# A change to a kernel

A Trainium2 kernel in raw Bass. Each change is traced through the code before it is run; then its result is given, and at the end why.

## The inputs

From the reference program:

~~~python
D_MODEL = 2048
BATCH = 1
SEQ = 256
DEPTH = 1
CHUNK = 64
MEM_LEN = 256
FOX_HEADS = 8
FOX_HEAD_DIM = 128
FOX_WIDTH = FOX_HEADS * FOX_HEAD_DIM
LRU_WIDTH = 1024
LRU_BLOCKS = 8
LRU_BLOCK_DIM = LRU_WIDTH // LRU_BLOCKS
LRU_CONV = 4
LRU_C = 8.0
MEM_HEADS = 4
MEM_HEAD_DIM = 256
MEM_WIDTH = MEM_HEADS * MEM_HEAD_DIM
N_BRANCH = 3
BRANCH_WIDTH = 1024
FFN_HIDDEN = 5632
FFN_CONV = 3
Q_BLOCK = 128
EPS = 1e-6
IN_COLS = 3 * FOX_WIDTH + FOX_HEADS + 2 * LRU_WIDTH + MEM_WIDTH + N_BRANCH * D_MODEL
kernel_name = 'fox_rglru_mem_gated_hybrid'
_drawn_inputs = setup_inputs
def setup_inputs(seed: int = 0) -> dict:
    key = jax.random.key(seed)
    ks = jax.random.split(key, 26)
    L = DEPTH
    f32 = jnp.float32
    def nrm(k, shape, fan_in):
        return jax.random.normal(k, shape, f32) * (fan_in ** -0.5)
    def gain(k, shape):
        return 1.0 + 0.02 * jax.random.normal(k, shape, f32)
    def bias(k, shape):
        return 0.01 * jax.random.normal(k, shape, f32)
    a_c = jax.random.uniform(ks[13], (L, LRU_WIDTH), f32, minval=0.9, maxval=0.999)
    sig = a_c ** (1.0 / LRU_C)
    lru_lambda = jnp.log(sig) - jnp.log1p(-sig)
    return {
        'x': jax.random.normal(ks[0], (BATCH, SEQ, D_MODEL), f32),
        'mem': jax.random.normal(ks[1], (BATCH, MEM_LEN, D_MODEL), f32),
        'g_mix': gain(ks[2], (L, D_MODEL)),
        'w_in': nrm(ks[3], (L, D_MODEL, IN_COLS), D_MODEL),
        'b_f': jax.random.uniform(ks[4], (L, FOX_HEADS), f32, minval=1.0, maxval=6.0),
        'g_q_fox': gain(ks[5], (L, FOX_HEAD_DIM)),
        'g_k_fox': gain(ks[6], (L, FOX_HEAD_DIM)),
        'w_lru_conv': nrm(ks[7], (L, LRU_CONV, LRU_WIDTH), LRU_CONV),
        'b_lru_conv': bias(ks[8], (L, LRU_WIDTH)),
        'w_rg_a': nrm(ks[9], (L, LRU_BLOCKS, LRU_BLOCK_DIM, LRU_BLOCK_DIM), LRU_BLOCK_DIM),
        'b_rg_a': bias(ks[10], (L, LRU_BLOCKS, LRU_BLOCK_DIM)),
        'w_rg_x': nrm(ks[11], (L, LRU_BLOCKS, LRU_BLOCK_DIM, LRU_BLOCK_DIM), LRU_BLOCK_DIM),
        'b_rg_x': bias(ks[12], (L, LRU_BLOCKS, LRU_BLOCK_DIM)),
        'lru_lambda': lru_lambda,
        'g_mem': gain(ks[14], (L, D_MODEL)),
        'w_mem_kv': nrm(ks[15], (L, D_MODEL, 2 * MEM_WIDTH), D_MODEL),
        'g_q_mem': gain(ks[16], (L, MEM_HEAD_DIM)),
        'g_k_mem': gain(ks[17], (L, MEM_HEAD_DIM)),
        'b_gate': bias(ks[18], (L, N_BRANCH, D_MODEL)),
        'w_branch': nrm(ks[19], (L, N_BRANCH, BRANCH_WIDTH, D_MODEL), BRANCH_WIDTH),
        'w_out': nrm(ks[20], (L, D_MODEL, D_MODEL), D_MODEL),
        'g_ffn': gain(ks[21], (L, D_MODEL)),
        'w_ffn_up': nrm(ks[22], (L, D_MODEL, 2 * FFN_HIDDEN), D_MODEL),
        'w_ffn_conv': nrm(ks[23], (L, FFN_CONV, 2 * FFN_HIDDEN), FFN_CONV),
        'b_ffn_conv': bias(ks[24], (L, 2 * FFN_HIDDEN)),
        'w_ffn_down': nrm(ks[25], (L, FFN_HIDDEN, D_MODEL), FFN_HIDDEN),
    }
def setup_inputs(seed=0):
    import zlib
    import numpy as np
    out = dict(_drawn_inputs(seed))
    spreads = {}
    factors = {'g_mix': 6.025,
     'g_q_fox': 8.0,
     'g_k_fox': 8.0,
     'b_lru_conv': 4.009,
     'b_rg_a': 50.786,
     'b_rg_x': 40.59,
     'g_mem': 8.0,
     'g_q_mem': 8.0,
     'g_k_mem': 8.0,
     'b_gate': 31.368,
     'g_ffn': 12.454,
     'b_ffn_conv': 25.305}
    for name, (base, spread) in spreads.items():
        noise = np.random.default_rng([zlib.crc32(name.encode()), seed]).standard_normal(out[name].shape)
        drawn = base * np.exp(spread * noise) if base else spread * noise
        out[name] = jnp.asarray(drawn.astype(out[name].dtype))
    for name, factor in factors.items():
        out[name] = (out[name] * factor).astype(out[name].dtype)
    return out
~~~

## The kernel

This version passes the check below. Parts that the changes do not touch are left out, as marked.

~~~python
from contextlib import ExitStack
import numpy as np
import concourse.bass as bass
from concourse import mybir
ALU = mybir.AluOpType
ACT = mybir.ActivationFunctionType
F32 = mybir.dt.float32
F32R = mybir.dt.float32r
AX_X = mybir.AxisListType.X
P = 128
T = 256
D = 2048
KT = D // P
BW = 1024
BT = BW // P
FFN = 5632
FT = FFN // P
EPS = 1e-6
UK, UC = 4, 256
SLOTS = 4
# ... lines 21 to 23 left out
CW = P + T
COL_Q, COL_K, COL_V, COL_FF = 0, BW, 2 * BW, 3 * BW
COL_LX = 3 * BW + 8
COL_LG, COL_MQ, COL_GATE = COL_LX + BW, COL_LX + 2 * BW, COL_LX + 3 * BW
PHASES = [("mv", 1, 2, 8, 512), ("mk", 1, 2, 8, 512), ("mq", 1, 2, 8, 512), ("lru", 4, 2, 4, 256), ("v", 1, 2, 8, 512),
# ... lines 29 to 35 stand in the diff
GROUPS = []
_u = 0
for _name, _n, _ng, _per, _ in PHASES:
    U0[_name], G0[_name] = _u, len(GROUPS)
    for _i in range(_n):
# ... lines 41 to 43 left out
U_ALL = _u
# ... lines 45 to 60 left out
NORMED = [("mk", 0), ("mk", 1), ("mq", 0), ("mq", 1), ("kq", 0), ("kq", 1), ("kq", 2), ("kq", 3)]
# ... lines 62 to 83 left out
    BASE[_k] = dict(_sum)
    for _e in _sum:
        _sum[_e] += _n * LEN[_k][_e]
SIDE_ALL = dict(_sum)
def side_count(kind, m, engine, step):
# ... lines 89 to 95 stand in the diff
        TOP = 212856
        def sb(name, shape, offset, dt=F32):
            return nc.alloc_sbuf_tensor_at(name, shape, dt, offset=SB0 + int(offset))
        def sem(name):
            return ctx.enter_context(nc.semaphore(name))
        W = sb("W", [P, SLOTS, UK, 2, UC], 0, F32R)
        raw = sb("raw", [P, SLOTS, UK, UC], 32 * KB)
        def wide_before(g):
# ... lines 104 to 109 stand in the diff
        merged = sb("merged", [P, KT, 2, T], M0, F32R)
        first_area = sb("mem_raw", [P, 24 * T], 94 * KB)
        mem_raw = first_area[:, 2 * T:18 * T].rearrange("p (k t) -> p k t", t=T)
        first_raw = [first_area[:, 16 * T:20 * T], first_area[:, 20 * T:24 * T], first_area[:, 0:4 * T]]
        unit_halves = [[first_area[:, o * T:(o + 2) * T].rearrange("p (k c) -> p k c", k=2) for o in offsets]
# ... lines 115 to 140 left out
        dec = {n: sb(f"dec_{n}", [8, T], G_0 + (12 + j) * KB) for j, n in enumerate(["z", "e", "u", "r"])}
        dec_l = sb("dec_l", [8, T], T0 + 2 * KB + 512)
        c_rows = nc.dram_tensor("c_rows", (8, T), F32, kind="Internal").ap()
        c_all = sb("c_all", [P, 8, T], 96 * KB)
        key_bias = sb("key_bias", [P, 8, CW], G_0)
# ... lines 146 to 153 stand in the diff
        up_c = {w: sb(f"up_c{w}", [P, 2, T], 184 * KB + 4160 + w * 2048) for w in range(2)}
        low = sb("low", [P, 2, 2, T], T0 + 6 * KB)
        next_free = [202 * KB]
        def const_sb(name, shape):
            t = sb(name, shape, next_free[0])
            next_free[0] += -(-4 * int(np.prod(shape[1:])) // 32) * 32
            return t
        par_sb = const_sb("par_sb", [P, N_PAR])
        ident = const_sb("ident", [P, P])
        rows_sel = const_sb("rows_sel", [P, 10])
        mask = const_sb("mask", [P, CW])
        ones = const_sb("ones", [P, P])
# ... lines 166 to 169 left out
        rstd_tok = const_sb("rstd_tok", [P, 2])
        head_ss = const_sb("head_ss", [P, 2, 4])
        head_rms = const_sb("head_rms", [P, 2, 4])
        mem_eps = const_sb("mem_eps", [P, 2])
        gk_s = const_sb("gk_s", [P, 1])
# ... lines 175 to 180 stand in the diff
        psM = ctx.enter_context(nc.psum_tensor("psM", [P, 4, 512], F32))
        raw_full = [sem(f"raw_full{s}") for s in range(SLOTS)]
        first_copied, first_hi, first_lo = sem("first_copied"), sem("first_hi"), sem("first_lo")
        first_in = [sem(f"first_in{c}") for c in range(3)]
        hi_done, lo_done = sem("hi_done"), sem("lo_done")
        pe_units = sem("pe_units")
        low_copied, evac_done = sem("low_copied"), sem("evac_done")
        side = {e: sem(f"side_{e}") for e in ("pe", "act", "dve", "pool")}
        mem_in = [sem(f"mem_in{c}") for c in range(4)]
        x_in = [sem(f"x_in{c}") for c in range(4)]
        gain_in, par_in, const_in, ff_in, rg_in = sem("gain_in"), sem("par_in"), sem("const_in"), sem("ff_in"), sem("rg_in")
        setup, ones_set, sum_step = sem("setup"), sem("ones_set"), {n: sem(f"sum_step_{n}") for n in ("mem", "x")}
        act_warm = sem("act_warm")
        sq_done = {n: sem(f"sq_done_{n}") for n in ("mem", "x")}
        summed = {n: sem(f"summed_{n}") for n in ("mem", "x")}
        mem_ss, mem_eps_set, mem_root, mem_rstd = sem("mem_ss"), sem("mem_eps_set"), sem("mem_root"), sem("mem_rstd")
        head_squares, head_root, head_inverse, turned, turned_out = \
            sem("head_squares"), sem("head_root"), sem("head_inverse"), sem("turned"), sem("turned_out")
        ss_done, rstd_done = sem("ss_done"), sem("rstd_done")
        x_scaled = sem("x_scaled")
        memX_hi, memX_lo, xX_hi, xX_lo = sem("memX_hi"), sem("memX_lo"), sem("xX_hi"), sem("xX_lo")
        ff_hi, ff_lo = sem("ff_hi"), sem("ff_lo")
        lam_act, lam_dve = sem("lam_act"), sem("lam_dve")
        c_out, c_in = sem("c_out"), sem("c_in")
# ... lines 205 to 219 stand in the diff
            return ap.bitcast(F32)
        QUARTER0, QUARTER_UNITS = U0["gate0"], U0["gate1"] - U0["gate0"]
        QUARTER_GROUPS = G0["gate1"] - G0["gate0"]
        quarter_groups = {last + 4 - QUARTER0: (ph[:-1], i, w, g - G0["gate0"])
# ... lines 224 to 226 left out
        def _(sp):
            def load(u):
                if u >= 2 + SLOTS:
                    sp.wait_ge(lo_done, u - 3)
                sp.dma_start(raw[:, u % SLOTS], w_units[u].rearrange("p (k c) -> p k c", k=UK)).then_inc(raw_full[u % SLOTS], 16)
            for c in range(3):
                sp.dma_start(first_raw[c], first_data[:, c]).then_inc(first_in[c], 16)
            def mem_tiles(c):
                sp.dma_start(mem_raw[:, 4 * c - 2:4 * c + 2], memT[:, 4 * c:4 * c + 4]).then_inc(mem_in[c], 16)
# ... lines 236 to 244 left out
            sp.dma_start(par_sb[:, KT:], par[:, KT:]).then_inc(par_in, 16)
            for c in range(4):
                load(8 + c)
                if c == 3:
                    sp.wait_ge(lo_done, 2)
                sp.dma_start(xs[:, 4 * c:4 * c + 4], xT[:, 4 * c:4 * c + 4]).then_inc(x_in[c], 16)
            sp.dma_start(rows_sel[:], shapes_const[:, P + CW:]).then_inc(const_in, 16)
            sp.dma_start(ident[:], shapes_const[:, 0:P]).then_inc(const_in, 16)
            sp.dma_start(mask[:], shapes_const[:, P:P + CW]).then_inc(const_in, 16)
            sp.dma_start(ff_raw[:], w_ff).then_inc(ff_in, 16)
            with sp.Fori(3, U_ALL // SLOTS) as i:
                for s in range(SLOTS):
# ... lines 257 to 265 stand in the diff
            def mm(*a, **kw):
                return nc.tensor.matmul(*a, skip_group_check=True, **kw)
            def group(phase, i, w, operand, hooks, per=4, coef=8, ready=None,
                      before=(0, 0)):
                b = 2 * (w % 2)
                g = G0[phase] + w
                if i is not None or g >= 2:
                    pe.wait_ge(evac_done, at(g - 1, i, NG[phase]) + before[1])
                last = per * UK - 1
                for n in range(per):
                    u = U0[phase] + per * w + n
                    s = u % SLOTS
                    pe.wait_ge(lo_done, at(u + 1, i, coef) + before[0])
                    if ready is not None:
                        ready(n)
                    for k in range(UK):
                        kt = n * UK + k
                        x_hl = operand(kt)
                        halves = [slice(t * P, t * P + P) for t in range(2)]
                        for t, ts in enumerate(halves):
                            mm(psG[:, b + t, :], W[:, s, k, 0, ts], x_hl, start=kt == 0, stop=False)
                        for t, ts in enumerate(halves):
                            ins = mm(psG[:, b + t, T:], W[:, s, k, 1, ts], x_hl[:, 0], start=False, stop=kt == last)
                    ins.then_inc(pe_units, 1)
                    if per * w + n in hooks:
                        hooks[per * w + n]()
            def wide_unit(u, n, per, b, operand):
                s = u % SLOTS
                for k in range(2):
                    kt = 2 * n + k
                    x_hl = operand(kt)
                    for x_part, w_part in ((0, 0), (0, 1), (1, 0)):
                        if u < 2 and x_part == 0:
# ... lines 299 to 301 left out
                            else:
                                pe.wait_ge(first_lo if k == 0 else lo_done, u + 1)
                        if x_part == 1 and operand is m_op and u < 16:
                            pe.wait_ge(memX_lo, kt + 1)
                        for t in range(2):
# ... lines 307 to 316 stand in the diff
                        ready(n)
                    wide_unit(u, n, per, 2 * (w % 2), operand)
                    if n in hooks:
                        hooks[n]()
# ... lines 321 to 326 left out
            def turn(j, **banks_free):
                def hook():
                    if j == 0:
                        pe.wait_ge(const_in, 48)
                        pe.wait_ge(root_done, 1)
                    else:
                        pe.wait_ge(turned_out, j)
                    side_waits(**banks_free)
                    pe.wait_ge(evac_done, NORM_GROUP[j] + 1)
                    for d in range(4):
                        for t in range(2):
                            o = d % 2 * T + t * P
                            ins = nc.tensor.transpose(psM[:, d // 2, o:o + P], normed[:, t, d * P:(d + 1) * P], ident[:])
                    ins.then_inc(turned, 1)
                return hook
            def attention_hooks(kind, m):
                A = att[kind]
# ... lines 344 to 369 left out
                                    ins = nc.tensor.transpose(psM[:, h, o:o + P], A["S"][:, h, qt, kt * P:kt * P + P], ident[:])
# ... lines 371 to 428 left out
            def plain(phase, i, hooks, operand=x_op, **kw):
                for w in range(2):
                    group(phase, i, w, operand, hooks, **kw)
# ... lines 432 to 447 left out
            def quarter(q, first_gate):
# ... lines 449 to 453 left out
                with pe.Fori(0, 3) as n:
                    for w in range(2):
                        group("branch0", n, w,
                              lambda kt: Y[:, bass.ds(n, 1), kt].rearrange("p a h t -> p (a h) t"),
                              {}, per=2, coef=4, before=before)
# ... lines 459 to 478 stand in the diff
            starts = {"normed": [last + 1 for last in (GROUPS[g][3] for g in NORM_GROUP)],
                      "mem": [U0["mq"] + 8 * (m + 1) for m in range(2)],
                      "lru": [U0["lru"] + 8 * (m + 1) for m in range(4)],
                      "decay": [U0["v"] + 8],
# ... lines 483 to 490 left out
        def _(act):
            def split(u, i=None, coef=8):
                s = u % SLOTS
                act.wait_ge(raw_full[s], at(16 * (u // SLOTS + (0 if s < 2 else 1)), i, 16 * coef // SLOTS))
                if u >= SLOTS:
                    act.wait_ge(pe_units, at(u - 3, i, coef))
                nc.scalar.activation(W[:, s, :, 0], raw[:, s], ACT.Copy).then_inc(hi_done, 1)
            def copy_low(g, last, i=None, coef=8, groups=2):
                act.wait_ge(pe_units, at(last + 1, i, coef))
                if g >= 2:
                    act.wait_ge(evac_done, at(g - 1, i, groups))
                b = 2 * (g % 2)
                nc.scalar.activation(low[:, g % 2], psG[:, b:b + 2, T:], ACT.Copy).then_inc(low_copied, 1)
# ... lines 504 to 509 left out
            def norm_squares(kind, j):
                g = NORM_GROUP[j]
                phase, w = NORMED[j]
# ... lines 513 to 516 left out
                for t in range(2):
                    for h in range(heads):
                        ins = nc.scalar.activation(squared[:, t, h * d:(h + 1) * d], psG[:, 2 * (w % 2) + t, h * d:(h + 1) * d], ACT.Square,
                                                   accum_out=head_ss[:, t, h:h + 1])
# ... lines 521 to 532 left out
            def turned_copied(kind, j):
                phase, w = NORMED[j]
                act.wait_ge(turned, j + 1)
                src = psM[:, 0:2, :].rearrange("p h (d t) -> p h d t", d=2)
# ... lines 537 to 539 left out
                else:
                    dst = att["mem"]["qT" if phase == "mq" else "kT"][:, 4 * w:4 * w + 4].rearrange("p (h d) t -> p h d t", d=2)
                    for d in range(2):
                        ins = nc.scalar.activation(dst[:, :, d], src[:, :, d], ACT.Copy,
                                                   scale=p1("g_qm", d) if phase == "mq" else gkm_s[:, d:d + 1])
                ins.then_inc(turned_out, 1)
            def exp(kind, m):
                A = att[kind]
                for h in range(2):
                    wait(dve=side_count(kind, m, "dve", f"row_max{h}"))
                    for qt in range(2):
                        if kind == "fox":
                            src = dst = causal(A["S"])[:, h, slice(0, P) if qt == 0 else slice(P, CW)]
                        else:
                            src, dst = psM[:, 2 + h, qt * T:(qt + 1) * T], A["S"][:, h, qt]
                        n = 2 * h + qt
                        ins = nc.scalar.activation(dst, src, ACT.Exp, bias=stat[:, 0, n:n + 1], scale=1.0,
                                                   accum_out=stat[:, 1, n:n + 1])
                    done(ins)
            def weights_copied(kind, m):
                A = att[kind]
# ... lines 561 to 563 left out
                else:
                    act.wait_ge(mem_rstd, 1)
                    for kt in range(2):
                        ins = nc.scalar.activation(A["PT"][:, :, kt], psM[:, 0:2, kt * T:(kt + 1) * T], ACT.Copy,
                                                   scale=rstd_tok[:, kt:kt + 1])
# ... lines 569 to 573 left out
            def attention_hi(kind, m):
                wait(pe=side_count(kind, m, "pe", "values"))
                ys, src = attention_y(kind, m)
# ... lines 577 to 620 left out
            hooks = build_hooks(steps_at)
# ... lines 622 to 707 left out
            def quarter(q, first=False):
                for k in range(4, QUARTER_UNITS + 4):
                    group = quarter_groups.get(k)
# ... lines 711 to 717 left out
                    if group and kind == "gate":
                        act.wait_ge(evac_done, at(G0["gate0"] + n + 1, q, QUARTER_GROUPS))
# ... lines 720 to 723 left out
                    if group and kind == "branch" and i == 2:
                        act.wait_ge(acc_added, q * 4 + (3 + w))
                        nc.scalar.activation(merged[:, bass.ds(q * 4 + 2 * w, 2), 0, :], acc[:, w], ACT.Copy, scale=0.5
                                             ).then_inc(merged_hi, 1)
# ... lines 728 to 751 stand in the diff
                    ins = nc.scalar.activation(up_c[w][:, t], up_pad[w][:, t, 2:], ACT.Identity,
                                               bias=p1("b_fconv", i * 2 + (w * FT + t)),
                                               scale=p1("w_fconv", i * 2 + (2 * 2 * FT + w * FT + t)))
                ins.then_inc(conv0, 1)
            def up_iteration(i, split_next, first=False):
# ... lines 757 to 762 stand in the diff
                    act.wait_ge(x2_ss, 1)
                    root_mean_square(rstd2[:], psM[:, 0, 0:T]).then_inc(root_done, 1)
                up_conv0(i, 0)
                split_next(0)
# ... lines 767 to 773 left out
                act.wait_ge(prod_done, i + 1)
                nc.scalar.activation(hidden[:, bass.ds(i * 2, 2), 0, :], up_c[1][:], ACT.Copy).then_inc(hidden_hi, 1)
            up_iteration(0, lambda k: split(U0["up"] + 8 + k), first=True)
            with act.Fori(1, FT // 2 - 1) as i:
# ... lines 778 to 795 stand in the diff
            def split(u, i=None, coef=8):
                s = u % SLOTS
                dve.wait_ge(hi_done, at(u + 1, i, coef))
                V.tensor_tensor(W[:, s, :, 1], raw[:, s], f32(W[:, s, :, 0]), ALU.subtract).then_inc(lo_done, 1)
            def copy_out(last, w, dst):
                dve.wait_ge(pe_units, last + 1)
                V.tensor_copy(dst, psG[:, 2 * w:2 * w + 2, :]).then_inc(evac_done, 1)
            def add_low(g, dst, i=None, groups=2):
                dve.wait_ge(low_copied, at(g + 1 - wide_before(g), i, groups))
                b = 2 * (g % 2)
                V.tensor_tensor(dst, psG[:, b:b + 2, 0:T], low[:, g % 2], ALU.add).then_inc(evac_done, 1)
# ... lines 807 to 814 left out
            def norm(kind, j):
                g = NORM_GROUP[j]
                phase, w = NORMED[j]
# ... lines 818 to 828 left out
            def row_max(kind, m):
                A = att[kind]
# ... lines 831 to 836 left out
                for h in range(2):
                    S = causal(A["S"])[:, h]
# ... lines 839 to 843 left out
            def weights(kind, m):
                A = att[kind]
                for h in range(2):
# ... lines 847 to 849 left out
                    for qt in range(2):
                        n = 2 * h + qt
                        S = A["S"][:, h, qt] if kind == "mem" else causal(A["S"])[:, h, slice(0, P) if qt == 0 else slice(P, CW)]
                        ins = V.tensor_scalar(S, S, stat[:, 2, n:n + 1], None, ALU.mult)
                    done(ins)
            def attention_lo(kind, m):
                wait(act=side_count(kind, m, "act", "y_hi"))
                if kind == "fox":
                    ys, src = Y[:, 0, 2 * m:2 * m + 2], psM[:, 2, :].rearrange("p (a t) -> p a t", a=2)
                else:
                    ys, src = Y[:, 2, 4 * m:4 * m + 4], psM[:, 2:4, :].rearrange("p h (a t) -> p (h a) t", a=2)
# ... lines 861 to 1077 left out
            def quarter(q, first=False):
                for k in range(4, QUARTER_UNITS + 4):
                    group = quarter_groups.get(k)
                    if group:
# ... lines 1082 to 1086 left out
                        else:
# ... lines 1088 to 1094 left out
                            V.scalar_tensor_tensor(dst, gates[:, i, w], 1.0, yd[:], ALU.add, ALU.mult).then_inc(gated, 1)
                            if i > 0:
                                dve.wait_ge(gated, q * 6 + (gated_before + 1))
                                if i == 2:
                                    dve.wait_ge(acc_added, q * 4 + (1 + w))
                                V.tensor_tensor(acc[:, w], acc[:, w], gates[:, i, w], ALU.add).then_inc(acc_added, 1)
# ... lines 1101 to 1104 left out
                    if group and kind == "branch" and i == 2:
                        dve.wait_ge(merged_hi, q * 2 + (w + 1))
                        m_rows = merged[:, bass.ds(q * 4 + 2 * w, 2)]
                        V.scalar_tensor_tensor(m_rows[:, :, 1, :], acc[:, w], 0.5, f32(m_rows[:, :, 0, :]), ALU.mult, ALU.subtract
                                               ).then_inc(merged_lo, 1)
# ... lines 1110 to 1139 stand in the diff
            dve.wait_ge(setup, 3)
            def up_scale(i, w):
                dve.wait_ge(evac_done, at(G0["up"] + w + 1, i, 2))
                V.tensor_tensor(up_pad[w][:, :, 2:], up_pad[w][:, :, 2:], rstd2.rearrange("p (a t) -> p a t", a=1).to_broadcast([P, 2, T]),
                                ALU.mult).then_inc(up_scaled, 1)
            def up_taps(i, w):
                for n, s_from, s_to in ((1, conv0, tap1), (0, tap1, tap0)):
                    dve.wait_ge(s_from, i * 2 + (w + 1))
                    for t in range(2):
                        ins = V.scalar_tensor_tensor(up_c[w][:, t], up_pad[w][:, t, n:n + T],
                                                     p1("w_fconv", i * 2 + (n * 2 * FT + w * FT + t)),
                                                     up_c[w][:, t], ALU.mult, ALU.add)
                    ins.then_inc(s_to, 1)
            def up_iteration(i, split_next, first=False):
# ... lines 1154 to 1159 stand in the diff
                    dve.wait_ge(root_done, 2)
                    V.reciprocal(rstd2[:], rstd2[:]).then_inc(rstd_done, 1)
                    dve.wait_ge(rstd_done, 2)
                up_scale(i, 0)
                up_taps(i, 0)
# ... lines 1165 to 1172 left out
                V.tensor_tensor(up_c[1][:], up_c[0][:], up_c[1][:], ALU.mult).then_inc(prod_done, 1)
                dve.wait_ge(hidden_hi, i + 1)
                hs = hidden[:, bass.ds(i * 2, 2)]
                V.tensor_tensor(hs[:, :, 1, :], up_c[1][:], f32(hs[:, :, 0, :]), ALU.subtract).then_inc(hidden_lo, 1)
            up_iteration(0, lambda k: split(U0["up"] + 8 + k), first=True)
            with dve.Fori(1, FT // 2 - 1) as i:
# ... lines 1179 to 1201 stand in the diff
            def wait(**need):
                for e, v in need.items():
                    if not is_zero(v):
                        pool.wait_ge(side[e], v)
            def done(ins):
                ins.then_inc(side["pool"], 1)
            def load_gates(m):
                if is_zero(m):
                    pool.wait_ge(pe_units, U0["mq"])
                wait(pe=side_count("lru", m, "pe", None))
                for j in range(2):
                    G.dma_start(lru["rg"][:, j], w_rg[j, bass.ds(m * 2, 2)].rearrange("b n c -> n b c")).then_inc(rg_in, 16)
# ... lines 1214 to 1220 left out
                wait(act=side_count("lru", m, "act", "exps"))
                done(G.tensor_tensor(L["aa"][:], L["a"][:], L["a"][:], ALU.mult))
            for m in range(4):
                lru_instance(m)
            wait(dve=side_count("decay", 0, "dve", "c"))
# ... lines 1226 to 1242 stand in the diff
    return rows.reshape(steps, P, cols).transpose(1, 0, 2).reshape(P, steps * cols)
def _unit_sources():
    sources = []
    for phase, i, w, last in GROUPS:
        per, cols = next((per, cols) for name, _, _, per, cols in PHASES if name == phase)
        q = int(phase[-1]) if phase[:-1] in ("gate", "branch") else 0
        steps = UK * UC // cols
        stride = 2 if phase == "mv" else 1
# ... lines 1251 to 1257 stand in the diff
                src, col = "w_in", COL_GATE + i * D + q * 2 * UC + w * UC
            elif phase == "mv":
                src, col = "w_mem_kv", BW + w * cols
            elif phase == "mk":
                src, col = "w_mem_kv", w * cols
            elif phase == "mq":
                src, col = "w_in", COL_MQ + w * cols
            elif phase == "lru":
                src, col = "w_in", (COL_LX if w == 0 else COL_LG) + i * UC
            elif phase == "v":
                src, col = "w_in", COL_V + w * cols
# ... lines 1269 to 1275 stand in the diff
    return [source for _, source in sorted(sources)]
def _tokens_last(x):
    return np.ascontiguousarray(x.T.reshape(KT, P, T).transpose(1, 0, 2))
def _columns(v):
    return np.reshape(v, (-1, P)).T
def kernel(x, mem, g_mix, w_in, b_f, g_q_fox, g_k_fox, w_lru_conv, b_lru_conv, w_rg_a, b_rg_a, w_rg_x, b_rg_x,
# ... lines 1282 to 1285 left out
    A = np.asarray
# ... lines 1287 to 1292 left out
    par = np.ascontiguousarray(np.concatenate(packed + [bf], axis=1))
# ... lines 1294 to 1297 left out
    shapes_const = np.concatenate([np.eye(P)] + mask + [-np.eye(P)[:, 0:8], high, ~high], axis=1).astype(np.float32)
# ... lines 1299 to 1301 left out
    memT = _tokens_last(A(mem)[0])
    units = np.stack([_unit(weights, source) for source in _unit_sources()])
    halves = units[0:2].reshape(2, P, 2, 2 * UC)
    first_data = np.ascontiguousarray(np.stack([
        np.concatenate([memT[:, 0:2].reshape(P, -1), halves[0, :, 0]], axis=1),
# ... lines 1307 to 1319 stand in the diff
~~~

## The check

Each version is built for the chip and then run in the instruction-level simulator with its race detector on. The run must end, and the outputs must be finite and agree with the reference within bounds. A version can fail by a data race, a semaphore race, a deadlock, NaN or inf, wrong values, a read of memory that it has not written, or a refusal by the build. The simulator fills memory that was never written with NaN and refuses most reads of bytes that still belong to an earlier tile.

## Change 1, to the kernel above

~~~diff
--- before.py
+++ after.py
@@ -29,7 +29,7 @@
           ("kq", 1, 4, 8, 512)]
 for _q in range(4):
     PHASES += [(f"gate{_q}", 3, 2, 4, 256), (f"branch{_q}", 3, 2, 2, 256)]
-PHASES += [("out", 4, 2, 4, 256), ("up", FT // 2, 2, 4, 256), ("down", 2, 4, FT // UK, 256)]
+PHASES += [("out", 1, 4, KT // 2, 512), ("up", FT // 2, 2, 4, 256), ("down", 1, 4, FT // 2, 512)]
 NG = {_name: _ng for _name, _, _ng, _, _ in PHASES}
 WIDE = {_name for _name, _, _, _, _cols in PHASES if _cols == 512}
 U0, G0 = {}, {}
@@ -89,7 +89,7 @@
     return m * LEN[kind][engine] + (BASE[kind][engine] + (STEP[kind][engine][step] if step else 0))
 def at(const, i, coef):
     return const if i is None else i * coef + const
-def hybrid_layer_kernel(nc, xT, memT, first_data, par, shapes_const, w_units, w_ff, w_rg, outT):
+def hybrid_layer_kernel(nc, xT, x_rows, memT, first_data, par, shapes_const, w_units, w_ff, w_rg, out):
     with ExitStack() as ctx:
         KB = 1024
         SB0 = 16512
@@ -104,6 +104,7 @@
             return sum(name in WIDE for name, _, _, _ in GROUPS[:g])
         X = sb("X", [P, KT, 2, T], 48 * KB, F32R)
         xs = sb("xs", [P, KT, T], 80 * KB)
+        x_tok = sb("x_tok", [P, 2, D], 80 * KB)
         Y = sb("Y", [P, 3, BT, 2, T], 96 * KB, F32R)
         M0, G_0, T0 = 144 * KB, 176 * KB, 192 * KB
         XM = sb("XM", [P, KT, 2, T], M0, F32R)
@@ -146,8 +147,8 @@
         gates = sb("gates", [P, 3, 2, 2, T], G_0)
         acc = sb("acc", [P, 2, 2, T], G_0 + 12 * KB)
         yd = sb("yd", [P, 2, T], T0 + 64)
-        sq2 = sb("sq2", [P, 2, 2, T], G_0)
-        sum2 = sb("sum2", [P, 2, T], G_0 + 4 * KB)
+        sq2 = sb("sq2", [P, 2, 512], G_0)
+        diag2 = sb("diag2", [P, 2, P], G_0 + 4 * KB)
         rstd2 = sb("rstd2", [P, T], T0 + 5 * KB)
         hidden = sb("hidden", [P, FT, 2, T], 96 * KB, F32R)
         up_pad = {w: sb(f"up_pad{w}", [P, 2, 2 + T], 184 * KB + w * 2080) for w in range(2)}
@@ -175,6 +176,8 @@
         gkm_s = const_sb("gkm_s", [P, 2])
         stat = const_sb("stat", [P, 3, 4])
         eps = const_sb("eps", [P, 4])
+        ss2 = const_sb("ss2", [P, 2, 4])
+        ss2_all = const_sb("ss2_all", [P, 2])
         lam_t = {n: sb(f"lam_{n}", [P, BT], G_0 + 11 * KB + 32 * j) for j, n in enumerate(["t", "e", "u", "m", "d", "l"])}
         assert next_free[0] <= TOP, next_free[0]
         psG = ctx.enter_context(nc.psum_tensor("psG", [P, 4, 512], F32))
@@ -205,15 +208,21 @@
         lru_conv0, lru_taps = sem("lru_conv0"), sem("lru_taps")
         gate_ready = sem("gate_ready")
         gated, acc_added, merged_hi, merged_lo = sem("gated"), sem("acc_added"), sem("merged_hi"), sem("merged_lo")
-        x2_done, x2_sq, x2_sum, x2_ss, root_done = \
-            sem("x2_done"), sem("x2_sq"), sem("x2_sum"), sem("x2_ss"), sem("root_done")
+        x_tok_in = sem("x_tok_in")
+        x2_turned, x2_sq, x2_sum, x2_diag, x2_ss, root_done = \
+            sem("x2_turned"), sem("x2_sq"), sem("x2_sum"), sem("x2_diag"), sem("x2_ss"), sem("root_done")
         h2_hi, h2_lo, up_scaled = sem("h2_hi"), sem("h2_lo"), sem("up_scaled")
         conv0, tap1, tap0, gelu_done = sem("conv0"), sem("tap1"), sem("tap0"), sem("gelu_done")
         prod_done, hidden_hi, hidden_lo = sem("prod_done"), sem("hidden_hi"), sem("hidden_lo")
-        out_done = sem("out_done")
+        first_half, out_done = sem("first_half"), sem("out_done")
         out_stored, last_stored = sem("out_stored"), sem("last_stored")
         def p1(name, j, n=1):
             return par_sb[:, bass.ds(j + PAR[name], n)]
+        out_rows = out.rearrange("(t p) d -> p t d", p=P)
+        def columns(w):
+            return slice(w * 512, (w + 1) * 512)
+        def turned_x2(k):
+            return psM[:, 2 * (k // 4 % 2) + k % 4 // 2, k % 2 * T:(k % 2 + 1) * T]
         def is_zero(m):
             return isinstance(m, int) and m == 0
         def f32(ap):
@@ -257,9 +266,9 @@
                     sp.wait_ge(lo_done, i * SLOTS + (s - 3))
                     src = w_units[bass.ds(i * SLOTS + s, 1)].rearrange("a p (k c) -> p (a k) c", k=UK)
                     sp.dma_start(raw[:, s], src).then_inc(raw_full[s], 16)
-            for t in (KT - 2, KT - 1):
-                sp.wait_ge(out_done, KT // 2)
-                sp.dma_start(outT[t * P:(t + 1) * P], xs[:, t]).then_inc(last_stored, 16)
+            for t in range(2):
+                sp.wait_ge(out_done, t + 1)
+                sp.dma_start(out_rows[:, t, columns(3)], x_tok[:, t, columns(3)]).then_inc(last_stored, 16)
             sp.wait_ge(last_stored, 32)
         @block.tensor
         def _(pe):
@@ -307,10 +316,10 @@
                             ins = mm(psG[:, b + t, :], x_hl[:, x_part, t * P:t * P + P], W[:, s, 2 * k:2 * k + 2, w_part],
                                      start=kt == 0 and x_part + w_part == 0, stop=kt == 2 * per - 1 and x_part == 1)
                 ins.then_inc(pe_units, 1)
-            def wide_group(phase, w, operand, hooks, ready=None):
-                g, per = G0[phase] + w, 8
+            def wide_group(phase, w, operand, hooks, ready=None, per=8, units=None):
+                g = G0[phase] + w
                 pe.wait_ge(evac_done, g - 1)
-                for n in range(per):
+                for n in range(units or per):
                     u = U0[phase] + per * w + n
                     pe.wait_ge(lo_done, u + 1)
                     if ready is not None:
@@ -459,20 +468,44 @@
             quarter(0, 2)
             with pe.Fori(1, 4) as q:
                 quarter(q, 0)
-            with pe.Fori(0, 4) as i:
-                plain("out", i, {}, operand=lambda kt: merged[:, kt], ready=lambda n: pe.wait_ge(merged_lo, 2 * n + 2))
+            def turn_x2(w):
+                def hook():
+                    pe.wait_ge(evac_done, G0["out"] + w + 1)
+                    if w >= 2:
+                        pe.wait_ge(h2_lo, w - 1)
+                    for d in range(4):
+                        for t in range(2):
+                            k = 4 * w + d
+                            ins = nc.tensor.transpose(turned_x2(k)[:, t * P:(t + 1) * P], x_tok[:, t, k * P:(k + 1) * P], ident[:])
+                    ins.then_inc(x2_turned, 1)
+                return hook
+            merged_op = lambda kt: merged[:, kt]
+            wide_group("out", 0, merged_op, {}, ready=lambda n: pe.wait_ge(merged_lo, n + 1))
+            for w in range(1, 4):
+                wide_group("out", w, merged_op, {0: turn_x2(w - 1)})
             def x2_sums():
-                pe.wait_ge(x2_sum, 8)
+                pe.wait_ge(h2_lo, 3)
+                pe.wait_ge(x2_diag, 1)
                 for t in range(2):
-                    ins = mm(psM[:, 0, 0:T], ones[:], sum2[:, t], start=t == 0, stop=t == 1)
+                    ins = mm(psM[:, 0, t * P:(t + 1) * P], ones[:], diag2[:, t], start=True, stop=True)
                 ins.then_inc(x2_ss, 1)
-            plain("up", None, {3: x2_sums}, ready=lambda n: pe.wait_ge(h2_lo, 2 * n + 2))
+            plain("up", None, {0: turn_x2(3), 3: x2_sums}, ready=lambda n: pe.wait_ge(h2_lo, n + 1))
             with pe.Fori(1, FT // 2) as i:
                 plain("up", i, {})
-            with pe.Fori(0, 2) as i:
-                for w in range(4):
-                    group("down", i, w, lambda kt: hidden[:, kt], {}, per=FT // UK, coef=4 * (FT // UK),
-                          ready=lambda n: pe.wait_ge(hidden_lo, 2 * n + 2))
+            hidden_op = lambda kt: hidden[:, kt]
+            per = FT // 2
+            wide_group("down", 0, hidden_op, {}, ready=lambda n: pe.wait_ge(hidden_lo, n + 1), per=per)
+            for w in range(1, 4):
+                wide_group("down", w, hidden_op, {}, per=per, units=per if w < 3 else per - 1)
+            s = (U_ALL - 1) % SLOTS
+            pe.wait_ge(lo_done, U_ALL)
+            for t in range(2):
+                for k in range(2):
+                    x_hl = hidden_op(FT - 2 + k)
+                    for x_part, w_part in ((0, 0), (0, 1), (1, 0)):
+                        ins = mm(psG[:, 2 + t, :], x_hl[:, x_part, t * P:t * P + P], W[:, s, 2 * k:2 * k + 2, w_part],
+                                 start=False, stop=k == 1 and x_part == 1)
+                ins.then_inc(first_half if t == 0 else pe_units, 1)
         evac_at = {last + 4: (g, ph, i, w) for g, (ph, i, w, last) in enumerate(GROUPS) if last + 4 <= U0["gate0"] + 3}
         def build_hooks(table):
             where = {}
@@ -728,24 +761,23 @@
             quarter(0, first=True)
             with act.Fori(1, 4) as q:
                 quarter(q)
-            def out_iteration(i, first=False):
-                for k in range(4, 12):
-                    w = {7: 0, 11: 1}.get(k)
-                    if w is not None:
-                        copy_low(G0["out"] + w, U0["out"] + k - 4, i)
-                    split(U0["out"] + k, i)
-                    if w is not None:
-                        act.wait_ge(x2_done, i * 2 + (w + 1))
-                        if not first:
-                            act.wait_ge(x2_sum, i * 2 + (w - 1))
-                        nc.scalar.activation(sq2[:, w], xs[:, bass.ds(i * 4 + 2 * w, 2)], ACT.Square).then_inc(x2_sq, 1)
-                        for t in range(2):
-                            row = i * 4 + (2 * w + t)
-                            ins = nc.scalar.activation(X[:, bass.ds(row, 1), 0, :], xs[:, bass.ds(row, 1)], ACT.Copy, scale=p1("g_ffn", row))
-                        ins.then_inc(h2_hi, 1)
-            out_iteration(0, first=True)
-            with act.Fori(1, 4) as i:
-                out_iteration(i)
+            def x2_squares(w):
+                act.wait_ge(evac_done, G0["out"] + w + 1)
+                if w > 0:
+                    act.wait_ge(x2_sq, w)
+                for t in range(2):
+                    ins = nc.scalar.activation(sq2[:, t], x_tok[:, t, columns(w)], ACT.Square, accum_out=ss2[:, t, w:w + 1])
+                ins.then_inc(x2_sq, 1)
+            def x2_hi(w):
+                act.wait_ge(x2_turned, w + 1)
+                for k in range(4 * w, 4 * w + 4):
+                    nc.scalar.activation(X[:, k, 0, :], turned_x2(k), ACT.Copy, scale=p1("g_ffn", k)).then_inc(h2_hi, 1)
+            for k in range(4, 36):
+                split(U0["out"] + k)
+                if k % 8 == 3:
+                    x2_squares(k // 8 - 1)
+                if k % 8 == 4 and k > 4:
+                    x2_hi(k // 8 - 1)
             def up_conv0(i, w):
                 act.wait_ge(up_scaled, i * 2 + (w + 1))
                 for t in range(2):
@@ -757,6 +789,8 @@
                 U = U0["up"]
                 for k in range(4, 7):
                     split(U + k, i)
+                    if first and k == 4:
+                        x2_hi(3)
                 copy_low(G0["up"], U + 3, i)
                 split(U + 7, i)
                 if first:
@@ -778,18 +812,8 @@
                 up_iteration(i, lambda k: split(U0["up"] + 8 + k, i))
             with act.Fori(FT // 2 - 1, FT // 2) as i:
                 up_iteration(i, lambda k: split(U0["down"] + k))
-            def down_iteration(i, more):
-                per = FT // UK
-                for k in range(4, 4 * per + 4):
-                    w = (k - 4) // per
-                    if (k - 4) % per == per - 1:
-                        copy_low(G0["down"] + w, U0["down"] + k - 4, i, coef=4 * per, groups=4)
-                    if k < 4 * per or more:
-                        split(U0["down"] + k, i, coef=4 * per)
-            with act.Fori(0, 1) as i:
-                down_iteration(i, True)
-            with act.Fori(1, 2) as i:
-                down_iteration(i, False)
+            for u in range(U0["down"] + 4, U_ALL):
+                split(u)
         @block.vector
         def _(dve):
             V = nc.vector
@@ -1110,30 +1134,32 @@
             quarter(0, first=True)
             with dve.Fori(1, 4) as q:
                 quarter(q)
-            def out_iteration(i, first=False):
-                for k in range(4, 12):
-                    w = {7: 0, 11: 1}.get(k)
-                    if w is not None:
-                        if first and w == 0:
-                            dve.wait_ge(gated, 24)
-                        else:
-                            dve.wait_ge(x2_done, i * 2 + w)
-                        add_low(G0["out"] + w, yd[:], i)
-                        dve.wait_ge(evac_done, at(G0["out"] + w + 1, i, 2))
-                        x_rows = xs[:, bass.ds(i * 4 + 2 * w, 2)]
-                        V.tensor_tensor(x_rows, x_rows, yd[:], ALU.add).then_inc(x2_done, 1)
-                    split(U0["out"] + k, i)
-                    if w is not None:
-                        dve.wait_ge(h2_hi, i * 2 + (w + 1))
-                        for t in range(2):
-                            row = i * 4 + (2 * w + t)
-                            x_row = X[:, bass.ds(row, 1)]
-                            ins = V.scalar_tensor_tensor(x_row[:, :, 1, :], xs[:, bass.ds(row, 1)], p1("g_ffn", row),
-                                                         f32(x_row[:, :, 0, :]), ALU.mult, ALU.subtract)
-                        ins.then_inc(h2_lo, 1)
-            out_iteration(0, first=True)
-            with dve.Fori(1, 4) as i:
-                out_iteration(i)
+            def x2_add(w):
+                dve.wait_ge(pe_units, U0["out"] + 8 * w + 8)
+                if w == 0:
+                    dve.wait_ge(x_tok_in, 16)
+                b = 2 * (w % 2)
+                tiles = x_tok[:, :, columns(w)]
+                V.tensor_tensor(tiles, psG[:, b:b + 2, :], tiles, ALU.add).then_inc(evac_done, 1)
+            def x2_lo(w):
+                for k in range(4 * w, 4 * w + 4):
+                    dve.wait_ge(h2_hi, k + 1)
+                    ins = V.scalar_tensor_tensor(X[:, k, 1, :], turned_x2(k), p1("g_ffn", k), f32(X[:, k, 0, :]),
+                                                 ALU.mult, ALU.subtract)
+                ins.then_inc(h2_lo, 1)
+            def x2_diagonal():
+                dve.wait_ge(x2_sq, 4)
+                V.tensor_reduce(ss2_all[:], ss2[:], AX_X, ALU.add).then_inc(x2_sum, 1)
+                dve.wait_ge(x2_sum, 1)
+                for t in range(2):
+                    ins = V.tensor_scalar(diag2[:, t], ident[:], ss2_all[:, t:t + 1], None, ALU.mult)
+                ins.then_inc(x2_diag, 1)
+            for k in range(4, 36):
+                if k % 8 == 3:
+                    x2_add(k // 8 - 1)
+                split(U0["out"] + k)
+                if k % 8 == 4 and k > 4:
+                    x2_lo(k // 8 - 1)
             for w in range(2):
                 ins = V.memset(up_pad[w][:, :, 0:2], 0.0)
             ins.then_inc(setup, 1)
@@ -1154,6 +1180,10 @@
                 U = U0["up"]
                 for k in range(4, 7):
                     split(U + k, i)
+                    if first and k == 4:
+                        x2_lo(3)
+                    if first and k == 5:
+                        x2_diagonal()
                 add_low(G0["up"], up_pad[0][:, :, 2:], i)
                 split(U + 7, i)
                 if first:
@@ -1179,23 +1209,20 @@
                 up_iteration(i, lambda k: split(U0["up"] + 8 + k, i))
             with dve.Fori(FT // 2 - 1, FT // 2) as i:
                 up_iteration(i, lambda k: split(U0["down"] + k))
-            def down_iteration(i, more):
-                per = FT // UK
-                for k in range(4, 4 * per + 4):
-                    w = (k - 4) // per
-                    if (k - 4) % per == per - 1:
-                        g = G0["down"] + w
-                        dve.wait_ge(out_done, i * 4 + w) if w else None
-                        add_low(g, yd[:], i, groups=4)
-                        dve.wait_ge(evac_done, at(g + 1, i, 4))
-                        tiles = xs[:, bass.ds(i * 8 + 2 * w, 2)]
-                        V.tensor_tensor(tiles, yd[:], tiles, ALU.add).then_inc(out_done, 1)
-                    if k < 4 * per or more:
-                        split(U0["down"] + k, i, coef=4 * per)
-            with dve.Fori(0, 1) as i:
-                down_iteration(i, True)
-            with dve.Fori(1, 2) as i:
-                down_iteration(i, False)
+            for w in range(4):
+                per = FT // 2
+                for u in range(U0["down"] + per * w + 4, U0["down"] + per * (w + 1) + 4):
+                    if u == U0["down"] + per * (w + 1) + 3 and w < 3:
+                        dve.wait_ge(pe_units, u - 3)
+                        b = 2 * (w % 2)
+                        tiles = x_tok[:, :, columns(w)]
+                        V.tensor_tensor(tiles, psG[:, b:b + 2, :], tiles, ALU.add).then_inc(evac_done, 1)
+                    if u < U_ALL:
+                        split(u)
+            for t in range(2):
+                dve.wait_ge(first_half, 1) if t == 0 else dve.wait_ge(pe_units, U_ALL)
+                tiles = x_tok[:, t, columns(3)]
+                V.tensor_tensor(tiles, psG[:, 2 + t, :], tiles, ALU.add).then_inc(out_done, 1)
         @block.gpsimd
         def _(pool):
             G = nc.gpsimd
@@ -1226,17 +1253,12 @@
             G.dma_start(c_rows, dec["u"][:]).then_inc(c_out, 16)
             pool.wait_ge(c_out, 16)
             G.dma_start(c_all[:], c_rows.rearrange("(a h) t -> a h t", a=1).to_broadcast([P, 8, T])).then_inc(c_in, 16)
-            for n in range(8):
-                pool.wait_ge(x2_sq, n + 1)
-                if n == 0:
-                    G.tensor_copy(sum2[:], sq2[:, 0]).then_inc(x2_sum, 1)
-                else:
-                    pool.wait_ge(x2_sum, n)
-                    G.tensor_tensor(sum2[:], sum2[:], sq2[:, n % 2], ALU.add).then_inc(x2_sum, 1)
-            with pool.Fori(0, KT // 2 - 1) as i:
-                pool.wait_ge(out_done, i + 1)
-                G.dma_start(outT[bass.ds(i * UC, UC), :].rearrange("(a p) t -> p a t", p=P), xs[:, bass.ds(i * 2, 2)]).then_inc(out_stored, 16)
-            pool.wait_ge(out_stored, 16 * (KT // 2 - 1))
+            pool.wait_ge(x_scaled, 4)
+            G.dma_start(x_tok[:], x_rows).then_inc(x_tok_in, 16)
+            for w in range(3):
+                pool.wait_ge(evac_done, G0["down"] + w + 1)
+                G.dma_start(out_rows[:, :, columns(w)], x_tok[:, :, columns(w)]).then_inc(out_stored, 16)
+            pool.wait_ge(out_stored, 48)
 def _unit(w, source):
     src, row, col, steps, cols = source
     rows = w[src][row:row + steps * P, col:col + cols]
@@ -1251,7 +1273,7 @@
         for k in range(per):
             row = k * steps * P
             if phase == "down":
-                src, row, col = "w_down", row, i * 4 * UC + w * UC
+                src, col = "w_down", w * cols
             elif phase[:-1] == "branch":
                 src, row, col = "w_branch", i * BW + row, q * 2 * UC + w * UC
             elif phase[:-1] == "gate":
@@ -1269,7 +1291,7 @@
             elif phase == "kq":
                 src, col = "w_in", (COL_Q if w % 2 else COL_K) + w // 2 * cols
             elif phase == "out":
-                src, col = "w_out", i * 2 * UC + w * UC
+                src, col = "w_out", w * cols
             else:
                 src, col = "w_up", i * UC + w * FFN
             sources.append((last - stride * (per - 1 - k), (src, row, col, steps, cols)))
@@ -1307,13 +1329,13 @@
         np.concatenate([halves[0, :, 1], halves[1, :, 0]], axis=1),
         np.concatenate([halves[1, :, 1], memT[:, 2:4].reshape(P, -1)], axis=1)], axis=1))
     arrays = {
-        "xT": _tokens_last(A(x)[0]), "memT": memT, "first_data": first_data, "par": par,
+        "xT": _tokens_last(A(x)[0]), "x_rows": np.ascontiguousarray(A(x)[0].reshape(2, P, D).transpose(1, 0, 2)), "memT": memT, "first_data": first_data, "par": par,
         "shapes_const": shapes_const, "w_units": units,
         "w_ff": np.ascontiguousarray(ff), "w_rg": np.stack([A(w_rg_a)[0], A(w_rg_x)[0]]),
     }
     nc = bacc.Bacc("TRN2", target_bir_lowering=False, num_devices=1)
     args = [nc.dram_tensor(n, a.shape, mybir.dt.from_np(a.dtype), kind="ExternalInput").ap() for n, a in arrays.items()]
-    args.append(nc.dram_tensor("outT", (D, T), F32, kind="ExternalOutput").ap())
+    args.append(nc.dram_tensor("out", (T, D), F32, kind="ExternalOutput").ap())
     hybrid_layer_kernel(nc, *args)
     r = run_bass_kernel_spmd(nc, [arrays], core_ids=[0])
-    return np.ascontiguousarray(r.results[0]["outT"].T)[None]
+    return r.results[0]["out"][None]
~~~

### Trace

1. The hunks, in order.
- `PHASES`: `out` becomes 4 wide groups of 8 units, `down` 4 wide groups of 22.
- Signature: `x_rows` and `out` are added.
- `x_tok` [P,2,2048] lies at 80 KB, over `xs`.
- `sq2` [P,2,512] lies at `G_0`, `diag2` at `G_0`+4 KB.
- Constants `ss2`, `ss2_all`.
- Semaphores `x_tok_in`, `x2_turned`, `x2_diag`, `first_half` are added, `x2_done` goes; helpers `columns`, `turned_x2` (psM).
- SP: last stores, `out_done` 1 and 2.
- `wide_group`: `per`, `units`.
- PE: `turn_x2`, `x2_sums`, `down`, and a hand-written last unit on psG banks 2 and 3.
- ACT: `x2_squares`, `x2_hi`, plain `down` splits.
- DVE: `x2_add`, `x2_lo`, `x2_diagonal`, `down` adds.
- Pool: `x_tok` load, three stores.
- Host: columns `w * cols`, `x_rows`, untransposed output.

2. Counts. `out` had 4·2·4 = 32 units and has 4·8 = 32. `down` had 2·4·11 = 88 and has 4·22 = 88, so `U_ALL` is unchanged. `add_low` for `up` subtracts `wide_before(g)`, which now includes the four `out` groups, and none of these calls `copy_low`. The `low_copied` count still matches.

3. `x_tok` load. Are the readers of `xs` finished? Pool waits `x_scaled` ≥ 4, after the DVE `decay` wait. The lines that read `xs` and increment `x_scaled` are left out. The first reader, `x2_add(0)`, has `dve.wait_ge(x_tok_in, 16)`, and all later readers wait on `evac_done` from `x2_add`. The load covers all 16 KB, so no unwritten byte is read.

4. `out` matmuls. Unit n reads kt = 2n and 2n+1. `merged_lo` rises once per two rows, so `n + 1` suffices; n = 7 needs 8, the total of 4 quarters × 2. Group w uses banks 2·(w%2) and waits `evac_done` ≥ g−1. With G = `G0["out"]`, w = 2 needs G+1, which `x2_add(0)` gives after reading banks 0 and 1. Bank reuse is ordered.

5. Progress through `out`, with U = `U0["out"]`. At k = 11 DVE `x2_add(0)` waits `pe_units` ≥ U+8, reached after unit 7, whose split came at k = 7. PE runs unit 8 and then `turn_x2(0)`, which waits G+1 and gets it. At k = 12 ACT's split needs U+9, then `x2_hi(0)` needs `x2_turned` ≥ 1. The middle trips k = 19/20 and 27/28 give w = 1 and 2. At k = 35, `x2_add(3)` needs U+32. The first `up` group waits G+3, runs unit 0 on `h2_lo` ≥ 1, then `turn_x2(3)` on G+4 and `h2_lo` ≥ 2. Unit 3 needs `h2_lo` ≥ 4. `x2_lo(3)` follows the split of `up`+4, which needs only `up` unit 0 finished. No cycle forms.

6. psM banks, writer against readers. `turned_x2(k)` is bank 2·(k//4%2) + k%4//2, columns (k%2)·256.
- k = 0: bank 0, columns 0:256.
- k = 1: bank 0, columns 256:512.
- k = 2 and 3: bank 1.
- k = 4 and 5: bank 2; k = 6 and 7: bank 3.
- k = 8 and 9: bank 0 again.

`turn_x2(2)` waits `h2_lo` ≥ 1. That increment sits on the last of `x2_lo(0)`, which waited `h2_hi` ≥ 4, so both readers have left banks 0 and 1. `x2_sums` writes bank 0 after `h2_lo` ≥ 3, the end of w = 2. PE's writes are therefore guarded against these readers.

7. psM banks, reader against reader. ACT runs four activations `activation(X[:, k, 0, :], turned_x2(k), ...).then_inc(h2_hi, 1)` with no wait between them. DVE runs `dve.wait_ge(h2_hi, k + 1)` and then `scalar_tensor_tensor(X[:, k, 1, :], turned_x2(k), ...)`. Can both engines be in one bank? For k = 0, DVE is released at `h2_hi` = 1 and reads bank 0, columns 0:256, on all 128 partitions. ACT's next instruction, k = 1, reads bank 0, columns 256:512, and waits on nothing from DVE. DVE's preceding split at k = 12 depends only on ACT's split just before `x2_hi(0)`, so DVE is ready at about that moment. The same pair recurs at k = 2/3, 4/5 and on to 14/15. For odd k the wait covers both halves, and ACT has moved to another bank. The Trainium skill, "PSUM — Partial Sum Buffer", states that two engines in one bank and quadrant collide, a ScalarE read with a VectorE read included, even on disjoint columns. The printed `copy_low`/`add_low` pair keeps such reads apart with `low_copied`. No semaphore does that here, so this is an unordered same-bank pair.

8. Sum of squares. ACT writes `ss2[:, t, w]` for t in 0..1 and w in 0..3, all eight entries. `x2_sq` ≥ w orders the reuse of `sq2`. DVE waits for 4, reduces, waits `x2_sum` ≥ 1, then writes `diag2`. `ones`ᵀ·diag puts token t·128+j's sum in column t·128+j on every partition. Both matmuls are complete groups, so the second `start=True` clears bits but leaves the first's data. `sq2` and `diag2` lie over `gates`; their writers follow `evac_done` G+1, which comes after the whole `merged` chain. `hidden` rows 40 to 43 reach 176 KB only near the end of `up`.

9. `down`, with Dn = `U0["down"]`. Unit n reads `hidden` rows 2n and 2n+1 on `hidden_lo` ≥ n+1, up to 22. The DVE add for w sits at u = Dn+22(w+1)+3 and waits u−3 = Dn+22(w+1), the end of the group. It increments `evac_done` to `G0["down"]`+w+1, the value the pool's store awaits. Group 3 runs 21 units, kt 0..41, and the tail covers kt 42 and 43 in slot (U_ALL−1)%4 after `lo_done` ≥ `U_ALL`. `first_half` sits on the last matmul to bank 2, so DVE reads bank 2 while PE writes only bank 3. `pe_units` reaches `U_ALL` on t = 1. The four stores cover columns 0:2048 of both token halves.

10. Removed blocks and legality. The pool's `sum2` loop, the `gated` ≥ 24 wait and the `x2_done` waits guarded `yd` and `sum2`, which these phases no longer use. Each new DVE instruction has one PSUM input. GpSimd touches no PSUM. Transposes are fp32 128×128 into PSUM. The constants grow by 64 bytes under a budget of 212856 − 206848 = 6008 bytes; the total cannot be formed because `N_PAR` and lines 166 to 169 are left out.

11. Weighing. Counts, progress, data flow and PE-against-reader ordering close. The one fault in the printed lines is step 7: ACT's read of `turned_x2(1)` and DVE's read of `turned_x2(0)` share psM bank 0 with nothing between them, and the pattern repeats eight times. It is met at the first `out` evacuation, before any `down` code. The remaining doubt is whether the detector reports a read against a read on disjoint columns, on which the Trainium skill does not say; if it does not, the version would likely pass. The forecast is a data race by PSUM bank conflict.

Verdict before the run: it fails with a data race (chance of passing: 27 in 100).

### Result

The version failed with a data race.

~~~text
PsumBankConflict: PSUM bank conflict (core 0): DVE READ(psM) and the earlier Activation READ(psM) both use PSUM bank 4, partitions 0-31, and nothing orders them: the earlier instruction is Activation instruction #607 and engine DVE is only synchronized with Activation instructions through #606.
Prior Instruction I-6344 : ACT Activation out=[dt.float32r@X_51_set+512:[[8192, 128], [1, 256]]] in=[dt.float32@psM_set+256:[[2048, 128], [1, 256]], 0, dt.float32@par_sb_108_set+33:[[519, 128], [1, 1]], 0] func=ActivationFunctionType.Copy  update:S[h2_hi]++1
Current Instruction I-8127 : DVE TensorScalarPtr wait:S[h2_hi]>=1 out=[dt.float32r@X_51_set+256:[[8192, 128], [1, 256]]] in=[dt.float32@psM_set:[[2048, 128], [1, 256]], dt.float32@par_sb_108_set+32:[[519, 128], [1, 1]], dt.float32@X_51_set:[[8192, 128], [1, 256]]] op0=AluOpType.mult reverse0=False op1=AluOpType.subtract reverse1=False apply_transpose=False is_tensor_scalar_addr=False is_scalar_tensor_tensor=True is_tensor_tensor_scan=False negate_second_output=False 
~~~

## Trying a fix

Step 7 found it: Activation I-6344 (#607) reads `psM_set+256`, `turned_x2(1)`; DVE I-8127 reads `psM_set` after `h2_hi` ≥ 1, synchronized only through #606. DVE must wait for both activations of a bank; `x2_lo` covers all eight pairs without an ACT wait.

~~~diff
--- before.py
+++ after.py
@@ -1144,5 +1144,5 @@
             def x2_lo(w):
                 for k in range(4 * w, 4 * w + 4):
-                    dve.wait_ge(h2_hi, k + 1)
+                    dve.wait_ge(h2_hi, k // 2 * 2 + 2)
                     ins = V.scalar_tensor_tensor(X[:, k, 1, :], turned_x2(k), p1("g_ffn", k), f32(X[:, k, 0, :]),
                                                  ALU.mult, ALU.subtract)
~~~

For k = 0 and 1 DVE now waits for `h2_hi` 2, then 4, up to 16, so ACT has left each bank before DVE reads it. ACT's four activations in `x2_hi` wait on nothing from DVE, so the larger count adds no cycle, and 16 increments exist. `turn_x2` and `x2_sums` keep their guards through `h2_lo`. The remaining risk is a second fault hidden by this one: the left-out readers of `xs`, or the new `down` tail. Chance of passing: 85 in 100.

The patched version passed the check.

The run confirms that waiting for `h2_hi` ≥ 2, 4, up to 16 clears the conflict, and no hidden second fault showed; the patched version was not run on a chip. The patch cures the fault. Odd k waits as before. It gives up the overlap of DVE's even-k read with ACT's odd-k read. "DVE must wait for both activations of a bank" is too strong: making ACT wait for DVE's read would order them too.

## Why change 1 failed

The Trainium skill, "PSUM — Partial Sum Buffer", gives the rule: two engines in one bank and quadrant collide, a ScalarE read with a VectorE read included, on disjoint columns too. Before the change these reads were of `xs` in SBUF, which has no PSUM bank to share. A run on a chip would be harmed when the reads overlap: by that page, status 1004 and mostly wrong data for the readers (not run on a chip).

The trace in hindsight. Step 7 decided it, using the bank map of step 6. Its eight pairs recount correctly. Four side remarks are false, and none bears on the verdict. Step 3 says that all later readers of `x_tok` wait on `evac_done` from `x2_add`, but the later adds on DVE wait on `pe_units` or `first_half`, and the stores wait on the `down` adds through `evac_done` or `out_done`; DVE's own earlier `dve.wait_ge(x_tok_in, 16)` puts them all after the load. Step 9 counts four stores, but the pool issues three and SP two, five in all; their coverage is as stated. Step 10 says that the `x2_done` waits guarded `yd` and `sum2`, but ACT's `act.wait_ge(x2_done, ...)` ordered its read of `xs` after DVE's add, a duty that `evac_done` takes over in `x2_squares`. Step 10 also gives each new DVE instruction one PSUM input, but those in `x2_diagonal` have none. Step 11's doubt is whether the detector reports two reads at disjoint columns, on which the Trainium skill does not say; for the chip, step 7 rightly cites the page that counts them as a collision. The result settles whether the detector reports such reads: it does. Step 3 rested on left-out lines for the `xs` readers and `x_scaled`. Step 4 rested on them for the w values behind eight `merged_lo` increments, and step 10 for the constants' total. The patched version leaves those places unchanged, so they hold in the simulator.

To carry over. When two engines access the same PSUM tensor piece by piece under a semaphore, map each piece to its bank and quadrant. Check that the count waited for comes after the first engine's last access there, or that the first engine's next access there waits for the second engine's. Two reads on disjoint columns of one bank and quadrant still need ordering.
